# A change to a kernel

A Trainium2 kernel in Tile. Each change is traced through the code before it is run; then its result is given, and at the end why.

## The inputs

From the reference program:

~~~python
D_MODEL = 1024
BATCH = 1
SEQ = 512
DEPTH = 1
DEC_BATCH = 1
DEC_SEQ = 64
PAST_LEN = 1024
CHUNK = 64
D_MIX = D_MODEL
N_HEADS = 8
HEAD_DIM = 64
ATTN_DIM = N_HEADS * HEAD_DIM
IDX_HEADS = 8
IDX_DIM = 64
TOPK_MAX = 256
CONV_DIM = D_MIX - ATTN_DIM
CONV_WIDTH = 31
D_FF = 4 * D_MODEL
Q_BLOCK = CHUNK
EPS = 1e-6
NEG_INF = -1e30
PROJ_SIZES = (ATTN_DIM, ATTN_DIM, ATTN_DIM, IDX_HEADS * IDX_DIM, IDX_DIM, IDX_HEADS, CONV_DIM, CONV_DIM)
PROJ_DIM = int(sum(PROJ_SIZES))
PROJ_SPLITS = tuple(int(v) for v in np.cumsum(PROJ_SIZES)[:-1])
kernel_name = "hybrid_dsa_conformer_stream_step"
_drawn_inputs = setup_inputs
def setup_inputs(seed: int = 0) -> dict:
    key = jax.random.key(seed)
    ks = jax.random.split(key, 24)
    nrm = lambda k, shape, scale: jax.random.normal(k, shape, jnp.float32) * scale
    return {
        "x_prompt": nrm(ks[0], (BATCH, SEQ, D_MODEL), 1.0),
        "x_sample": nrm(ks[1], (DEC_BATCH, DEC_SEQ, D_MODEL), 1.0),
        "c_prompt": nrm(ks[2], (BATCH, D_MODEL), 1.0),
        "c_sample": nrm(ks[3], (DEC_BATCH, D_MODEL), 1.0),
        "cache_k": nrm(ks[4], (DEPTH, DEC_BATCH, PAST_LEN, N_HEADS, HEAD_DIM), 1.0),
        "cache_v": nrm(ks[5], (DEPTH, DEC_BATCH, PAST_LEN, N_HEADS, HEAD_DIM), 1.0),
        "cache_kidx": nrm(ks[6], (DEPTH, DEC_BATCH, PAST_LEN, IDX_DIM), 1.0),
        "state_conv": nrm(ks[7], (DEPTH, DEC_BATCH, CONV_WIDTH - 1, CONV_DIM), 0.5),
        "w_ada": nrm(ks[8], (DEPTH, D_MODEL, 6 * D_MODEL), 0.5 * D_MODEL ** -0.5),
        "b_ada": nrm(ks[9], (DEPTH, 6 * D_MODEL), 0.02),
        "norm1_g": 1.0 + nrm(ks[10], (DEPTH, D_MODEL), 0.02),
        "w_in": nrm(ks[11], (DEPTH, D_MODEL, PROJ_DIM), D_MODEL ** -0.5),
        "conv_w": nrm(ks[12], (DEPTH, CONV_WIDTH, CONV_DIM), CONV_WIDTH ** -0.5),
        "conv_b": nrm(ks[13], (DEPTH, CONV_DIM), 0.02),
        "conv_ln_g": 1.0 + nrm(ks[14], (DEPTH, CONV_DIM), 0.02),
        "conv_ln_b": nrm(ks[15], (DEPTH, CONV_DIM), 0.02),
        "w_out": nrm(ks[16], (DEPTH, D_MIX, D_MODEL), D_MIX ** -0.5),
        "norm2_g": 1.0 + nrm(ks[17], (DEPTH, D_MODEL), 0.02),
        "w_ff1": nrm(ks[18], (DEPTH, D_MODEL, D_FF), D_MODEL ** -0.5),
        "w_ff2": nrm(ks[19], (DEPTH, D_FF, D_MODEL), D_FF ** -0.5),
        "final_g": 1.0 + nrm(ks[20], (D_MODEL,), 0.02),
    }
def setup_inputs(seed=0):
    import zlib
    import numpy as np
    out = dict(_drawn_inputs(seed))
    spreads = {}
    factors = {'cache_k': 3.119,
     'norm1_g': 2.803,
     'conv_b': 8.0,
     'conv_ln_g': 26.945,
     'conv_ln_b': 25.196,
     'norm2_g': 6.245,
     'final_g': 8.379}
    for name, (base, spread) in spreads.items():
        noise = np.random.default_rng([zlib.crc32(name.encode()), seed]).standard_normal(out[name].shape)
        drawn = base * np.exp(spread * noise) if base else spread * noise
        out[name] = __import__('jax').numpy.asarray(drawn.astype(out[name].dtype))
    for name, factor in factors.items():
        out[name] = (out[name] * factor).astype(out[name].dtype)
    return out
~~~

## The kernel

This version passes the check below. Parts that the changes do not touch are left out, as marked.

~~~python
from contextlib import ExitStack
import concourse.bass as bass
import concourse.tile as tile
from concourse import mybir
from concourse._compat import with_exitstack
FT = mybir.dt.float32
FR = mybir.dt.float32r
BF = mybir.dt.bfloat16
I32 = mybir.dt.int32
AF = mybir.ActivationFunctionType
OP = mybir.AluOpType
AX = mybir.AxisListType
D = 1024
NK = 8
SEQ, SAMP = 512, 64
TOK = SEQ + SAMP
HALF = TOK // 2
JS = (slice(0, HALF), slice(HALF, TOK))
LS = (slice(0, 320), slice(320, TOK))
LT = ((0, 128), (128, 128), (256, 64), (320, 128), (448, 128))
SEGS = (((0, HALF, 0),), ((0, SEQ - HALF, 0), (SEQ - HALF, HALF, 1)))
PAST = 1024
KEYS = PAST + SAMP
KH = KEYS // 2
CH = ((0, 512), (512, 1024), (1024, KEYS))
NKEY = (128, 256, 384, 512)
TOPS = 256
FF = 4096
NP_ = 4
KP = FF // 128 // NP_
W = 31
ADA = 10
VEC, PEC = (0, 3), (1, 2)
P = dict(PRW=30, TPE=5, CS0=43, KYW=5, TAP=2, T0=20, IDX=2, TKS=12, ATT=4, SMP=6, MOD=21, CPW=15, MODL=6, S0=4, KEYW=5, TAPW=8, SCW=14, MODW=20, QIW=6, CSW=16, TKW=9, TK2=2, TKP=2, ATW=6, SMW=6, TT=3, CN1=8, CN2=21, CN3=8, RT=3, CNW=17)
HALO = W - 1
UW = HALO + SEQ + HALO + SAMP
CW = UW - HALO
CT = CW // 3
RW = CT + 28
EPS = 1e-6
NEG = -1e30
SENT = -3e38
FMAX = 3.4028234663852886e38
BIG = 1e33
SLOPES = [2.0 ** -(h + 1) for h in range(8)]
C_Q, C_K, C_V, C_QI, C_KI, C_GA, C_GB = 0, 512, 1024, 1536, 2048, 2120, 2632
WI_SCALE = 0.3535533845424652 * 0.125
SH1, SC1, G1, SH2, SC2, G2 = range(6)
R_B, R_G1, R_G2, R_CB, R_LG, R_LB, R_N = 0, 48, 56, 64, 68, 72, 76
A, B, S = slice(0, 64), slice(64, 128), slice(SEQ, TOK)
def f(ap):
    return ap.bitcast(FT)
def pump(g, n):
    for _ in range(n):
        next(g, None)
def chain(*gs):
    for g in gs:
        yield from g
@with_exitstack
def step_kernel(ctx: ExitStack, tc: tile.TileContext, io):
    nc = tc.nc
    act, dve, pool, pe = nc.scalar, nc.vector, nc.gpsimd, nc.tensor
    def new_pool(stack, name, bufs=1):
        return stack.enter_context(tc.tile_pool(name=name, bufs=bufs, reuse_waits="tile"))
    cst = new_pool(ctx, "cst")
    wgt = new_pool(ctx, "wgt", 2)
    med = new_pool(ctx, "med", 8)
    sml = new_pool(ctx, "sml", 8)
    big = new_pool(ctx, "big", 13)
    ps = ctx.enter_context(tc.tile_pool(name="ps", bufs=1, space=bass.MemoryType.PSUM))
    def mt(shape, dt, name, tag="m", bufs=2):
        return med.tile(shape, dt, name=name, tag=tag, bufs=bufs)
    def bank(tag, bufs):
        return ps.tile([128, 512], FT, name="ps_" + tag, tag=tag, bufs=bufs)
    def p_acc():
        return bank("acc", 3)
    def p_lg():
        return bank("lg", 2)
    def p_tp():
        return bank("tp", 2)
    def p_av():
        return bank("av", 1)
    def copy_to(eng, out, in_, scale=None):
        if eng is act:
            act.activation(out, in_, AF.Copy, scale=1.0 if scale is None else scale)
        elif eng is pool:
            pool.tensor_scalar(out, in_, 1.0, 1.0, op0=OP.mult, op1=OP.mult)
        elif scale is None:
            eng.tensor_copy(out, in_)
        else:
            eng.tensor_scalar(out, in_, scale, None, op0=OP.mult)
    def sub(eng, out, a, b):
        eng.tensor_tensor(out, a, b, op=OP.subtract)
    x_p, x_s = io["x_prompt"][0], io["x_sample"][0]
    w_ada, w_in, w_out = io["w_ada"][0], io["w_in"][0], io["w_out"][0]
    w_ff1, w_ff2 = io["w_ff1"][0], io["w_ff2"][0]
    def xtile(i):
        return (x_p[128 * i:128 * i + 128], 128) if i < 4 else (x_s, SAMP)
    start = ExitStack()
    stp = new_pool(start, "start")
    rows = stp.tile([128, 128], FT, name="rows")
    crow = stp.tile([16, 128], FT, name="crow")
# ... lines 103 to 107 left out
    for i in range(5):
        src, n = xtile(i)
        t = stp.tile([128, D], FT, name=f"xtok{i}")
# ... lines 111 to 115 left out
    BLOCKS = ((0, 2), (2, 2), (4, 2), (6, 1), (7, 1))
    def load_block(b):
        f0, nf = BLOCKS[b]
        tiles = []
        for v in range(2):
            for kh in range(2):
                t = stp.tile([128, 4, 256], FT, name="ada", tag="ada", bufs=ADA)[:, :, :128 * nf]
                c0 = 1024 * v + 128 * f0
                nc.sync.dma_start(t, w_ada[512 * kh:512 * kh + 512, c0:c0 + 128 * nf].rearrange("(k p) c -> p k c", p=128))
                tiles.append(t)
        return tiles
    wraw = {}
    def load_w(name, src, r0, c0, n=128):
        raw = wgt.tile([128, NK, 128], FT, name="wraw", tag="wraw", bufs=3)
        nc.sync.dma_start(raw[:, :, :n], src[r0:r0 + 1024, c0:c0 + n].rearrange("(k p) c -> p k c", p=128))
        wraw[name] = (raw, n)
    def split_w(name, hi=None, lo=None, eng=pool):
        raw, n = wraw.pop(name)
        if hi is None:
            hi = wgt.tile([128, NK, 128], FR, name="whi", tag="whi", bufs=2)
            lo = wgt.tile([128, NK, 128], FR, name="wlo", tag="wlo", bufs=2)
        copy_to(act, hi[:, :, :n], raw[:, :, :n])
        sub(eng, lo[:, :, :n], raw[:, :, :n], f(hi[:, :, :n]))
        return hi, lo, n
    small = stp.tile([128, 2, 512], FT, name="small")
# ... lines 141 to 156 left out
    ident = cst.tile([128, 128], FT, name="ident")
    par = cst.tile([128, 128], FT, name="par")
    ones = cst.tile([128, 128], FT, name="ones")
    onec = cst.tile([128, 128], FT, name="onec")
    eps = cst.tile([128, 1], FT, name="eps")
    jp = stp.tile([128, 128], FT, name="jp")
# ... lines 163 to 172 left out
    cs = cst.tile([128, NK, 32], FT, name="cs")
    pool.memset(cs, 0.0)
    cols = cst.tile([128, 128], FT, name="cols")
    def columns():
        t = p_tp()
        pe.transpose(t[:, :16], crow, ident[:16, :16])
        for s in range(2):
            act.activation(cs[:, :, s], t[:, 8 * s:8 * s + 8], AF.Silu)
        t = p_tp()
        pe.transpose(t[:, :R_N], rows[:R_N, :], ident[:R_N, :R_N])
        copy_to(dve, cols[:, :R_N], t[:, :R_N])
    mod = cst.tile([128, 6, 2, 8], FT, name="mod")
    sel = cst.tile([128, 2, 2], FT, name="sel")
    iv = ident.rearrange("p (v h x) -> p v h x", h=2, x=32)
    dve.tensor_tensor(sel, iv[:, :, 0, 0:2], iv[:, :, 1, 0:2], op=OP.add)
    def mod_steps(g, f0, nf, operand):
# ... lines 189 to 200 left out
        for c in range(nf):
            pe.matmul(t[:, 4 * c:4 * c + 4], lhsT=m[:, 128 * c:128 * c + 128], rhs=sel, start=True, stop=True)
        r = slice(f0, f0 + nf)
        src = t[:, :4 * nf].rearrange("p (c v s) -> p v s c", v=2, s=2)
        def both(c0):
            return cols[:, None, c0:c0 + nf].to_broadcast([128, 2, nf])
        for v in range(2):
            dve.tensor_tensor(mod[:, 2 * g + v, :, r], src[:, v], both(R_B + 16 * g + 8 * v + f0), op=OP.add)
        if g != 1:
            o = mod[:, SC1 if g == 0 else SC2, :, r]
            dve.scalar_tensor_tensor(o, o, 1.0, both((R_G1 if g == 0 else R_G2) + f0), op0=OP.add, op1=OP.mult)
    ssq = cst.tile([128, 8], FT, name="ssq")
    hat = stp.tile([128, NK, TOK], FT, name="hat")
    def rms(i):
        t, n = xt[i]
        junk = mt([128, D], BF, "junk")
        r = ssq[:n, i:i + 1]
        act.activation(junk[:n], t[:n], AF.Square, accum_out=r)
        act.activation(r, r, AF.Sqrt, bias=eps[:n], scale=1.0 / D)
        dve.reciprocal(r, r)
        dve.tensor_scalar(t[:n], t[:n], r, None, op0=OP.mult)
    def turn_in(i):
        t, n = xt[i]
        for b in range(2):
            p = p_lg() if b else p_acc()
            for c in range(4):
                k = 4 * b + c
                pe.transpose(p[:, n * c:n * c + n], t[:n, 128 * k:128 * k + 128], ident[:n, :n])
            copy_to(act if b else dve, hat[:, 4 * b:4 * b + 4, 128 * i:128 * i + n],
                    p[:, :4 * n].rearrange("p (k c) -> p k c", k=4))
    hT = []
    def modulate(k):
        h = big.tile([128, 2, TOK], FR, name="h", tag="b")
        full = mt([128, TOK], FT, "hfull")
        for s, r in ((0, slice(0, SEQ)), (1, S)):
            a, b = mod[:, SC1, s, k:k + 1], mod[:, SH1, s, k:k + 1]
            act.activation(h[:, 0, r], hat[:, k, r], AF.Identity, scale=a, bias=b)
            dve.tensor_scalar(full[:, r], hat[:, k, r], a, b, op0=OP.mult, op1=OP.add)
        sub(dve, h[:, 1, :], full, f(h[:, 0, :]))
        hT.append(h)
    def mm3(out, w, src, cs_, first, last):
        hi, lo = w
        pe.matmul(out, lhsT=hi, rhs=src[:, 0, cs_], start=first, stop=False)
        pe.matmul(out, lhsT=hi, rhs=src[:, 1, cs_], start=False, stop=False)
        pe.matmul(out, lhsT=lo, rhs=src[:, 0, cs_], start=False, stop=last)
    behind = [None]
    raws, ready, side, flags = [], [], [], set()
    def w_cols(c0):
        return w_in[:, c0:c0 + 128].rearrange("(k p) c -> p k c", p=128)
    def w_rows(hf, mm):
        return w_out[512 * hf:512 * hf + 512, 256 * mm:256 * mm + 256].rearrange("(k p) c -> p k c", p=128)
    def f_rows(src, r0, c0):
        return src[r0:r0 + 1024, c0:c0 + 128].rearrange("(k p) c -> p k c", p=128)
    order = [w_cols(C_QI + 128 * p) for p in range(4)]
    for c in (1, 2, 3):
        order += [w_cols(C_GB + 128 * c), w_cols(C_GA + 128 * c)]
    for p in range(4):
        order += [w_cols(c0 + 128 * p) for c0 in (C_V, C_K, C_Q)]
    order += [w_rows(hf, mm) for hf in (1, 0) for mm in range(4)]
    for part in range(NP_):
        order += [f_rows(w_ff1, 0, 128 * (KP * part + m)) for m in range(KP)]
        order += [f_rows(w_ff2, 128 * KP * part, 128 * m) for m in range(NK)]
    stay = []
    def fetch():
        if order:
            raw = wgt.tile([128, 1024], FT, name="wraw", tag="wraw", bufs=3)
            src = order.pop(0)
            nc.sync.dma_start(raw.rearrange("p (k c) -> p k c", k=src.shape[1]), src)
            raws.append(raw)
    def split():
        if raws:
            raw = raws.pop(0)
            hi, lo = stay.pop(0)() if len(stay) > len(raws) + len(order) else [
                wgt.tile([128, 1024], FR, name=nm, tag=nm, bufs=2) for nm in ("whi", "wlo")]
            for c in (slice(0, 512), slice(512, 1024)):
                copy_to(act, hi[:, c], raw[:, c])
                behind[0] = pool.tensor_tensor(lo[:, c], raw[:, c], f(hi[:, c]), op=OP.subtract).ins
            ready.append((hi, lo))
    def take():
        fetch()
        w = ready.pop(0)
        split()
        return w
    def spawn(g, wait=1):
        side.append([wait, g])
    def tick():
        for e in list(side):
            e[0] -= 1
            if e[0] <= 0:
                try:
                    e[0] = next(e[1]) or 1
                except StopIteration:
                    side.remove(e)
    def until(cond):
        while not cond():
            tick()
    def mtile(evac):
        hi, lo = take()
        for j in range(2):
            t = p_acc()
            for k in range(NK):
                c = slice(128 * k, 128 * k + 128)
                mm3(t[:, :HALF], (hi[:, c], lo[:, c]), hT[k], JS[j], k == 0, k == NK - 1)
                tick()
            evac(j, t[:, :HALF], JS[j])
    def evac_stack(dst, scale):
        def go(j, p, cs_):
            copy_to(act, dst[A, 0, cs_], p[A], scale)
            copy_to(act, dst[B, 1, cs_], p[B], scale)
            for o, s, hi in ((dst[B, 0, cs_], A, dst[A, 0, cs_]), (dst[A, 1, cs_], B, dst[B, 1, cs_])):
                if scale is None:
                    sub(dve, o, p[s], f(hi))
                else:
                    dve.scalar_tensor_tensor(o, p[s], scale, f(hi), op0=OP.mult, op1=OP.subtract)
        return go
    kiw = mt([128, TOK], FT, "kiw")
    kip = big.tile([128, 2, TOK], FR, name="kip", tag="b")
    def evac_ki(j, p, cs_):
        copy_to(dve, kiw[:72, cs_], p[:72])
        copy_to(act, kip[A, 0, cs_], p[A])
        copy_to(act, kip[B, 0, cs_], p[A])
        sub(dve, kip[A, 1, cs_], p[A], f(kip[A, 0, cs_]))
        sub(dve, kip[B, 1, cs_], p[A], f(kip[A, 0, cs_]))
    banks = []
    fw = {}
    def first_w(m, eng):
        hl = [stp.tile([128, NK, 128], FR, name=f"fw{m}{z}") for z in range(2)]
        fw[m] = split_w(("ki", "gb0", "ga0")[m], *hl, eng=eng)
    def front(b):
        f0, nf = BLOCKS[b]
        g = mod_steps(0, f0, nf, lambda v, kh, kk: ada[b][2 * v + kh][:, kk, :])
        next(g)
        yield
        pump(g, 1)
        for k in range(f0, f0 + nf):
            modulate(k)
            yield
    def products(k, *ms):
        h = hT[k]
        for i in ((0, 1), (2,)):
            for m in ms:
                hi, lo, n = fw[m]
                for j in range(2):
                    t = banks[2 * m + j][:n, :HALF]
                    for z in i:
                        w, x = ((hi, 0), (lo, 0), (hi, 1))[z]
                        pe.matmul(t, lhsT=w[:, k, :n], rhs=h[:, x, JS[j]], start=k + z == 0, stop=k == NK - 1 and z == 2)
    cw = cst.tile([128, 4, W], FT, name="cw")
    us = cst.tile([128, 4, 32], FT, name="us")
    wcol = cst.tile([128, 128], FT, name="wcol")
    i4 = cst.tile([128, 32], FT, name="i4")
# ... lines 352 to 372 left out
    for i in range(5):
# ... lines 374 to 377 left out
        turn_in(i)
    def step(*todo):
        if not banks:
            banks.extend([p_acc(), p_acc(), p_acc(), p_lg(), p_lg(), p_av()])
        for e in todo:
            if isinstance(e, int):
                next(fr[e])
            else:
                products(*e)
# ... lines 387 to 400 left out
    ckr = big.tile([128, 8, 2, 64], FT, name="ckr", tag="b")
# ... lines 402 to 413 left out
    drm = mid.enter_context(tc.tile_pool(name="drm", bufs=1, space=bass.MemoryType.DRAM))
    def dt_(shape, dt, name):
        return mdp.tile(shape, dt, name=name, tag="d", bufs=7)
    def conv_pe(c):
# ... lines 418 to 420 left out
        ud = drm.tile([128, UW + 4], FT, name="ud", tag="ud", bufs=2)
# ... lines 422 to 440 left out
    yc = [mdp.tile([128, CW], FT, name=f"yc{c}") for c in range(4)]
    def glu_evac(c):
        u[c] = mdp.tile([128, UW + 4], FT, name="u", tag="u", bufs=4)
# ... lines 444 to 448 left out
        def evac_gb(j, p, cs_):
            act.activation(sig[:, cs_], p, AF.Sigmoid)
        def evac_ga(j, p, cs_):
            for a, b, s in SEGS[j]:
                o = HALO + HALF * j + a + HALO * s
                dve.tensor_tensor(u[c][:, o:o + b - a], p[:, a:b], sig[:, HALF * j + a:HALF * j + b], op=OP.mult)
        return evac_gb, evac_ga
    def conv_state(c):
        t = p_tp()
        for s, o in enumerate((SEQ, SEQ + HALO + SAMP)):
            pe.transpose(t[:HALO, 128 * s:128 * s + 128], u[c][:, o:o + HALO], ident)
        m = mt([128, 2, 128], FT, "cso")
        copy_to(act, m[:HALO], t[:HALO, :256].rearrange("p (s x) -> p s x", s=2))
        for s, nm in enumerate(("conv_prompt", "conv_sample")):
            nc.sync.dma_start(io[nm][0, 0][:, 128 * c:128 * c + 128], m[:HALO, s])
        yield
    def glu(c):
        evac_gb, evac_ga = glu_evac(c)
        mtile(evac_gb)
        mtile(evac_ga)
        spawn(conv_state(c), P["CSW"])
        flags.add(("glu", c))
    def conv_taps(c):
        for j in range(W):
            src, w = u[c][:, j:j + CW], cw[:, c, j:j + 1]
            if j == 0:
                dve.tensor_scalar(yc[c], src, w, cols[:, R_CB + c:R_CB + c + 1], op0=OP.mult, op1=OP.add)
            else:
                dve.scalar_tensor_tensor(yc[c], src, w, yc[c], op0=OP.mult, op1=OP.add)
            yield
# ... lines 479 to 482 left out
    qi = [big.tile([128, 2, TOK], FR, name="qi", tag="b") for _ in range(4)]
    diag = mdp.tile([128, 12, 128], FR, name="diag")
    kiwt = mdp.tile([128, 5, 72], FT, name="kiwt")
    wsc = mdp.tile([128, 4, 8], FT, name="wsc")
    wss = mdp.tile([128, 4], FT, name="wss")
    kic = [dt_([128, 1024], FR, "kic") for _ in range(2)]
    score = [None] + [mdp.tile([128, 512], FT, name="score", tag="pT", bufs=4)[:, :NKEY[i]] for i in (1, 2, 3)]
    dm = [mdp.tile([128, NKEY[i]], FR, name=f"dm{i}") for i in range(4)]
# ... lines 491 to 514 left out
    def bump():
        qdone[0] += 1
        yield
    def scores():
        qis = dt_([128, 4, 2, SAMP], FR, "qis")
        sacc = dt_([128, KEYS], FT, "sacc")
        sful.append(big.tile([128, KH], FT, name="sful", tag="b"))
# ... lines 522 to 551 left out
        def total():
            for a, b, bank_ in ((0, 512, p_lg), (512, KH, p_tp)):
                t = bank_()
                for s in range(2):
                    pe.matmul(t[64 * s:64 * s + 64, :b - a], lhsT=par[:, :64], rhs=sacc[:, KH * s + a:KH * s + b], start=True,
                              stop=True, tile_position=(0, 64 * s), skip_group_check=True)
                copy_to(act, sful[0][:, a:b], t[:, :b - a])
                yield 2
            spawn(topk_sample(sful[0]), 1)
# ... lines 561 to 573 left out
    def distance(i):
        n = NKEY[i]
        d = mdp.tile([128, 512], FT, name="dist", tag="pr", bufs=2)[:, :n]
        with tc.issue_after(behind[0]):
            pool.iota(d, pattern=[[-1, n]], base=128 * i, channel_multiplier=1, allow_small_or_imprecise_dtypes=True)
        act.activation(d, d, AF.Abs)
        return d
    last = [None]
    def topk_prompt():
        def steps(*ts):
            m8 = [sml.tile([128, 8], FT, name="m8", tag="m8") for _ in ts]
            for m, i in zip(m8, ts):
                dve.max(m, score[i])
            for m, i in zip(m8, ts):
                last[0] = dve.match_replace(score[i], m, score[i], SENT).ins
        def penalty(i):
            n = NKEY[i]
            pen = mt([128, 512], FT, "pen")
            dve.tensor_scalar(pen[:, :n], score[i], SENT, BIG, op0=OP.not_equal, op1=OP.mult)
            last[0] = dve.tensor_tensor(dm[i], pen[:, :n], distance(i), op=OP.add).ins
            flags.add(("dm", i))
# ... lines 595 to 604 left out
    bits = mdp.tile([128, 16, 3], I32, name="bits")
    low = [29, 27, 25, 24] + list(range(22, -1, -2))
    dms = []
    def topk_sample(sful):
        sg = mdp.tile([128, 24], FT, name="sg")
# ... lines 610 to 613 left out
        dms.append(big.tile([128, KEYS], FR, name="dms", tag="b"))
        gc = mdp.tile([128, 2, KH], BF, name="gc", tag="sp", bufs=1)
        eq, cum = gc[:, 0], gc[:, 1].bitcast(mybir.dt.int16)
        def swap(dst, src):
            for o, i in ((A, B), (B, A)):
                dve.tensor_scalar(dst[o], src[i], -1.0, None, op0=OP.mult)
        def count(thr, op):
            dve.tensor_scalar(cum, sful, thr, 0.0, op0=op, op1=OP.add, accum_out=cnt)
            swap(oth, cnt)
            sub(dve, cnt, cnt, oth)
# ... lines 624 to 668 left out
    qbd = mdp.tile([128, 4, 2, 128], FR, name="qbd")
    ksn = mdp.tile([128, 4, 2, SAMP], FR, name="ksn")
    vsn = mdp.tile([SAMP, 512], FT, name="vsn")
    st = {}
    def qkv(p):
# ... lines 674 to 676 left out
        def evac_q(j, t, cs_):
            n = HALF if j == 0 else SEQ - HALF
            r = slice(HALF * j, HALF * j + n)
            for s, (own, oth) in enumerate(((A, B), (B, A))):
                copy_to(act, qd[s][own, 0, r], t[own, :n], 0.125)
                copy_to(act, qd[s][oth, 0, r], t[own, :n], 0.125)
                dve.scalar_tensor_tensor(qd[s][own, 1, r], t[own, :n], 0.125, f(qd[s][own, 0, r]), op0=OP.mult, op1=OP.subtract)
                copy_to(act, qd[s][oth, 1, r], f(qd[s][own, 1, r]))
                if j:
                    o = qbd[own, p, :, 64 * s:64 * s + 64]
                    copy_to(act, o[:, 0], t[own, n:HALF], 0.125)
                    dve.scalar_tensor_tensor(o[:, 1], t[own, n:HALF], 0.125, f(o[:, 0]), op0=OP.mult, op1=OP.subtract)
        def evac_k(j, t, cs_):
            n = HALF if j == 0 else SEQ - HALF
            r = slice(HALF * j, HALF * j + n)
            copy_to(act, kst[A, 0, r], t[A, :n])
            copy_to(act, kst[B, 1, r], t[B, :n])
            sub(dve, kst[B, 0, r], t[A, :n], f(kst[A, 0, r]))
            sub(dve, kst[A, 1, r], t[B, :n], f(kst[B, 1, r]))
            if j:
                copy_to(act, ksn[:, p, 0], t[:, n:HALF])
                sub(dve, ksn[:, p, 1], t[:, n:HALF], f(ksn[:, p, 0]))
            copy_to(act, kv[:, 0, cs_], t)
        def evac_v(j, t, cs_):
            copy_to(act, kv[:, 1, cs_], t)
        def tokens(z):
# ... lines 703 to 705 left out
            m = mdp.tile([128, 4, 128], FT, name="kvtok", tag="kv", bufs=2) if z else mt([128, 4, 128], FT, "ktok")
# ... lines 707 to 729 left out
    def attn_prompt(p):
# ... lines 731 to 734 left out
        mixT[p] = big.tile([128, 2, TOK], FR, name="mix", tag="b")
        units = [(i, s) for i in range(4) for s in range(2)]
        prob, probT = {}, {}
        def logits(x):
# ... lines 739 to 744 left out
            prob[x] = pt = mdp.tile([128, 512], FT, name="prob", tag="pr", bufs=2)
            m = sml.tile([128, 4], FT, name="mx", tag="mx")
# ... lines 747 to 750 left out
        def turn(x):
            i, s = units[x]
            pt, t = prob.pop(x), p_tp()
            for c in range(i + 1):
                pe.transpose(t[:, 128 * c:128 * c + 128], pt[:, 128 * c:128 * c + 128], ident)
            probT[x] = mdp.tile([128, 512], FT, name="probT", tag="pT", bufs=4)
            copy_to(act, probT[x][:, :NKEY[i]], t[:, :NKEY[i]])
        def values(i):
            av = p_av()
            pts = [probT.pop(2 * i + s) for s in range(2)]
            for c in range(i + 1):
                for s in range(2):
                    pe.matmul(av[64 * s:64 * s + 64, :128], lhsT=vt[:, c, 64 * s:64 * s + 64],
                              rhs=pts[s][:, 128 * c:128 * c + 128], start=c == 0, stop=c == i, tile_position=(0, 64 * s),
                              skip_group_check=True)
            r = slice(128 * i, 128 * i + 128)
            copy_to(act, mixT[p][:, 0, r], av[:, :128])
            sub(dve, mixT[p][:, 1, r], av[:, :128], f(mixT[p][:, 0, r]))
# ... lines 769 to 779 left out
    def attn_sample(p):
        def load(nm, c):
            t = mdp.tile([128, 4, 128], FT, name="ct", tag="ct", bufs=2)
            src = io[nm][0, 0].rearrange("(i p) h d -> p i (h d)", p=128)
            nc.sync.dma_start(t, src[:, 4 * c:4 * c + 4, 128 * p:128 * p + 128])
            return t
# ... lines 786 to 789 left out
        pt = mdp.tile([128, KEYS], FT, name="sprob", tag="sp", bufs=1)
        m = sml.tile([128, 8], FT, name="mx", tag="mx")
        kk = {2: ksn[:, p]}
        def kturn(c):
            t = p_tp()
            for i in range(4):
                pe.transpose(t[:, 128 * i:128 * i + 128], ck[c][:, i], ident)
            kk[c] = mdp.tile([128, 2, 512], FR, name="kT", tag="kT", bufs=1)
            copy_to(act, kk[c][:, 0], t)
            sub(dve, kk[c][:, 1], t, f(kk[c][:, 0]))
        def logits(c):
            a, b = CH[c]
            n = b - a
            t = p_lg()
            k = kk.pop(c)
            for x, (ql, kl) in enumerate(((0, 0), (0, 1), (1, 0))):
                pe.matmul(t[:, :n], lhsT=qbd[:, p, ql], rhs=k[:, kl], start=x == 0, stop=False)
            pe.matmul(t[:, :n], lhsT=diag[:, 8 + p, :], rhs=dms[0][:, a:b], start=False, stop=True)
            copy_to(act, pt[:, a:b], t[:, :n])
            dve.tensor_reduce(m[:, c:c + 1], t[:, :n], axis=AX.X, op=OP.max)
# ... lines 810 to 818 left out
        act.activation(pt, pt, AF.Exp, bias=m[:, 3:4], accum_out=m[:, 4:5])
# ... lines 820 to 823 left out
        for b, (a, e) in enumerate(CH):
# ... lines 825 to 829 left out
            pT = mdp.tile([128, 512], FT, name="sprobT", tag="pT", bufs=4)
# ... lines 831 to 844 left out
    def mod_rest():
        def load(g, fb):
            tl = []
            for v in range(2):
                t = mdp.tile([128, NK, 128], FT, name="ada2", tag="ada2", bufs=2)
                c0 = 2048 * g + 1024 * v + 128 * fb
                nc.sync.dma_start(t, w_ada[:, c0:c0 + 128].rearrange("(k p) c -> p k c", p=128))
                tl.append(t)
            return tl
        todo = [(g, fb) for g in (1, 2) for fb in range(8)]
# ... lines 855 to 862 left out
    def spread(acc, scale, dst, dg):
        t = p_tp()
        pe.matmul(t[:, 0:5], lhsT=ones, rhs=ones[:, 0:5], start=True, stop=True)
        for i in range(5):
            n = 128 if i < 4 else SAMP
            pe.matmul(t[:n, i:i + 1], lhsT=acc[:, 128 * i:128 * i + n], rhs=ones[:, 0:1], start=True, stop=True)
        r = sml.tile([128, 8], FT, name="rs", tag="rs", bufs=2)[:, :5]
        act.activation(r, t[:, :5], AF.Sqrt, bias=eps, scale=scale)
        dve.reciprocal(r, r)
        dgv = dg.rearrange("p (i c) -> p i c", i=5)
        dve.tensor_tensor(dgv, ident[:, None, :].to_broadcast([128, 5, 128]), r[:, :, None].to_broadcast([128, 5, 128]), op=OP.mult)
        yield P["CN3"]
        ta, tb = p_tp(), p_tp()
        pe.matmul(ta, lhsT=ones, rhs=dg[:, :SEQ], start=True, stop=True)
        pe.matmul(tb[:, :SAMP], lhsT=ones, rhs=dg[:, SEQ:TOK], start=True, stop=True)
        copy_to(act, dst[:, :SEQ], ta)
        copy_to(act, dst[:, S], tb[:, :SAMP])
        yield
    mixC = []
    def conv_norm():
        while "taps" not in flags:
            yield
        sm = mdp.tile([128, UW + 4], FT, name="csum", tag="u", bufs=4)
# ... lines 886 to 889 left out
        YR = ((0, SEQ, 0), (SEQ, TOK, SEQ + HALO))
# ... lines 891 to 893 left out
        s2 = mdp.tile([128, UW + 4], FT, name="csq", tag="u", bufs=4)
# ... lines 895 to 908 left out
    def mix_conv():
        for c in range(4):
            m = big.tile([128, 2, TOK], FR, name="mixc", tag="b")
            copy_to(act, m[:, 0], yc[c][:, :TOK])
            sub(dve, m[:, 1], yc[c][:, :TOK], f(m[:, 0]))
            mixC.append(m)
    x1 = []
    def residual_in():
        for _ in range(4):
            x1.append(big.tile([128, 2, TOK], FT, name="x1", tag="b"))
        todo = [(b, i) for b in range(2) for i in range(5)]
        xs = []
        def load():
            if todo:
                b, i = todo.pop(0)
                src, n = xtile(i)
                t = dt_([128, 512], FT, "xre")
                nc.sync.dma_start(t[:n], src[:, 512 * b:512 * b + 512])
                xs.append((t, n))
# ... lines 928 to 941 left out
    def residual(t, r, m, g):
        xm = x1[m // 2][:, m % 2]
        for s, a, b in ((0, r.start, min(r.stop, SEQ)), (1, max(r.start, SEQ), r.stop)):
            if a < b:
                dve.scalar_tensor_tensor(xm[:, a:b], t[:, a - r.start:b - r.start], mod[:, g, s, m:m + 1], xm[:, a:b],
                                         op0=OP.mult, op1=OP.add)
    def out_half(src, done):
        late = []
        for mm in range(4):
# ... lines 951 to 965 left out
    def prepare():
# ... lines 967 to 977 left out
        for p in range(4):
            for s in range(2):
                r = slice(64 * s, 64 * s + 64)
                pool.tensor_scalar(diag[r, 8 + p, :], ident[r], -SLOPES[2 * p + s], 1.0, op0=OP.mult, op1=OP.mult)
        yield
    def samples():
        for p in range(4):
            yield from attn_sample(p)
    def convs_pe():
        for c in PEC:
            while "scores" not in flags or ("glu", c) not in flags:
                yield
            yield 8
            yield from conv_pe(c)
    def convs():
        taps = [conv_taps(c) for c in range(4)]
        yield P["S0"]
        for _ in range(P["T0"]):
            next(taps[0])
            yield P["TPE"]
        while "prompt" not in flags:
            yield
        for c in VEC:
            for _ in range(W - P["T0"] if c == 0 else W):
                with tc.issue_after(last[0]):
                    next(taps[c])
                yield P["TAP"]
        flags.add("taps")
    with tc.manual_schedule(engines={mybir.EngineType.PE}):
# ... lines 1007 to 1023 left out
        for p in range(4):
            qkv(p)
        until(lambda: "norm" in flags)
        mix_conv()
        spawn(residual_in())
        out_half(mixC, lambda m, j: None)
        until(lambda: not side)
    mid.close()
    late = ctx.enter_context(ExitStack())
    ffp = new_pool(late, "ff")
    def ft_(shape, dt, name):
        return ffp.tile(shape, dt, name=name, tag="d", bufs=21)
    mlp = ExitStack()
    mlp.enter_context(tc.manual_schedule(engines={mybir.EngineType.PE, mybir.EngineType.Activation, mybir.EngineType.DVE,
                                                  mybir.EngineType.Pool}))
    act.activation(ssq[:, 7:8], eps, AF.Sqrt)
    s2 = ft_([128, TOK], FT, "s2x")
    h2 = [ft_([128, 2, TOK + 2], FR, "h2") for _ in range(NK)]
    for m, h in enumerate(h2):
        copy_to(act, h[:, 0, TOK:], mod[:, SH2, :, m])
    for m, h in enumerate(h2):
        sub(dve, h[:, 1, TOK:], mod[:, SH2, :, m], f(h[:, 0, TOK:]))
    owed = []
    def settle():
        while owed:
            owed.pop(0)()
    def norm2(m, j):
        xm, h, r = x1[m // 2][:, m % 2], h2[m], JS[j]
        settle()
        q = p_tp()[:, :HALF]
        segs = [(slice(HALF * j + o, HALF * j + e), mod[:, SC2, s, m:m + 1]) for o, e, s in SEGS[j]]
        for c, a in segs:
            act.activation(h[:, 0, c], xm[:, c], AF.Copy, scale=a)
        act.activation(q, xm[:, r], AF.Square)
        def rest():
            for c, a in segs:
                dve.scalar_tensor_tensor(h[:, 1, c], xm[:, c], a, f(h[:, 0, c]), op0=OP.mult, op1=OP.subtract)
            if m == 0:
                copy_to(dve, s2[:, r], q)
            else:
                dve.tensor_tensor(s2[:, r], q, s2[:, r], op=OP.add)
        owed.append(rest)
    out_half(mixT, norm2)
    settle()
    rbc = ft_([128, TOK], FT, "rbc")
    dg = ft_([128, 640], FT, "dg2")
    turns = [0]
    def p_ff():
        turns[0] += 1
        return (p_av, p_lg, p_lg, p_acc, p_acc, p_acc)[turns[0] % 6]()
    def weight():
        return [w.rearrange("p (k c) -> p k c", k=NK) for w in take()]
    def group(t, w, src, r, ks):
        for k in ks:
            mm3(t, (w[0][:, k], w[1][:, k]), src[k], r, k == 0, k == NK - 1)
    FRONT, LAST = range(NK - 1), range(NK - 1, NK)
    JX = (slice(0, HALF), slice(HALF, TOK + 2))
    def ff1(ts, parts=(range(NK),)):
        w = weight()
        for ks in parts:
            for j in (1, 0):
                if j not in ts:
                    ts[j] = p_ff()[:, :HALF + 2 * j]
                group(ts[j], w, h2, JX[j], ks)
            yield
    def ff1_evac(ts):
        a = ft_([128, 2, TOK], FR, "a")
        z = mt([128, TOK], FT, "z")
        bs = sml.tile([128, 2], FT, name="bs", tag="bs")
        copy_to(dve, bs, ts[1][:, HALF:HALF + 2])
        def half(j):
            r, q = JS[j], ts[j][:, :HALF]
            dve.tensor_tensor(z[:, r], q, rbc[:, r], op=OP.mult)
            settle()
            for o, e, s in SEGS[j]:
                y = z[:, HALF * j + o:HALF * j + e]
                act.activation(y, y, AF.Relu, bias=bs[:, s:s + 1])
            act.activation(q, z[:, r], AF.Square)
            def rest():
                copy_to(dve, a[:, 0, r], q)
                sub(dve, a[:, 1, r], q, f(a[:, 0, r]))
            owed.append(rest)
        half(1)
        half(0)
        return a
    def first_layer(part):
        a_ = []
        if part == 0:
            t0, t1 = {}, {}
            g = ff1(t0, (FRONT, LAST))
            scales = spread(s2, 1.0 / D, rbc, dg)
            next(g)
            pump(scales, 1)
            pump(g, 2)
            pump(ff1(t1), 2)
            pump(scales, 2)
            a_ += [ff1_evac(t0), ff1_evac(t1)]
        while len(a_) < KP:
            t = {}
            pump(ff1(t), 2)
            a_.append(ff1_evac(t))
        settle()
        return a_
    def second_layer(ws, ms, a_, rs):
        gs = [(m, r, p_ff()[:, :r.stop - r.start]) for m in ms for r in rs]
        for m, r, t in gs:
            group(t, ws[m], a_, r, FRONT)
        for m, r, t in gs:
            group(t, ws[m], a_, r, LAST)
            residual(t, r, m, G2)
    for part in range(NP_ - 1):
        a_ = first_layer(part)
        for m in range(NK):
            ws = {m: weight()}
            if m == 0:
                second_layer(ws, (m,), a_, JS[::-1])
            else:
                for r in JS:
                    t = p_ff()[:, :HALF]
                    group(t, ws[m], a_, r, range(NK))
                    residual(t, r, m, G2)
    def kept(m):
        if m < 4:
            return [big.tile([128, 1024], FR, name="wl", tag="b") for _ in range(2)]
        return [ft_([128, 1024], FR, "wl") for _ in range(2)]
    stay += [lambda m=m: kept(m) for m in range(NK)]
    a_ = first_layer(NP_ - 1)
    fg = ft_([128, D], FT, "fg")
    g = io["final_g"]
    nc.sync.dma_start(fg, bass.AP(tensor=g.tensor, offset=g.offset, ap=[[0, 128], [1, D]]))
    fs = cst.tile([128, 5, 8], FT, name="fs")
    def final(i, o, n, ks, y, p):
        t = p()
        w = 128 * len(ks)
        for c, k in enumerate(ks):
            pe.transpose(t[:n, 128 * c:128 * c + 128], x1[k // 2][:, k % 2, o:o + n], ident)
        r = slice(128 * ks[0], 128 * ks[0] + w)
        dve.tensor_tensor(y[:n, r], t[:n, :w], fg[:n, r], op=OP.mult)
        junk = mt([128, 512], FT, "junk2")
        act.activation(junk[:n, :w], t[:n, :w], AF.Square, accum_out=fs[:n, i, ks[0] // 2:ks[0] // 2 + 1])
    def finish(i0, i1, ys):
        n = LT[i0][1]
        v = fs[:n, i0:i1]
        dve.tensor_reduce(v[:, :, 4:5], v[:, :, :4], axis=AX.X, op=OP.add)
        act.activation(v[:, :, 5:6], v[:, :, 4:5], AF.Sqrt, bias=eps[:n], scale=1.0 / D)
        dve.reciprocal(v[:, :, 6:7], v[:, :, 5:6])
        for i, y in zip(range(i0, i1), ys):
            o = LT[i][0]
            dve.tensor_scalar(y[:n, :512], y[:n, :512], fs[:n, i, 6:7], None, op0=OP.mult)
            act.activation(y[:n, 512:], y[:n, 512:], AF.Copy, scale=fs[:n, i, 6:7])
            for c in (slice(0, 512), slice(512, D)):
                if o < SEQ:
                    nc.sync.dma_start(io["y_prompt"][0, o:min(o + n, SEQ), c], y[:min(n, SEQ - o), c])
                if o + n > SEQ:
                    nc.sync.dma_start(io["y_sample"][0, :, c], y[SEQ - o:n, c])
    pool.memset(fs, 0.0)
    ws = [weight(), weight()]
    second_layer(ws, (0, 1), a_, LS[:1])
    for m in range(2, NK):
        ws.append(weight())
        t = p_ff()[:, :320]
        group(t, ws[m], a_, LS[0], range(NK))
        residual(t, LS[0], m, G2)
    ys = [big.tile([128, D], FT, name="y", tag="b") for _ in range(2)]
    for m in range(NK):
        t = p_ff()[:, :TOK - 320]
        group(t, ws[m], a_, LS[1], range(NK))
        residual(t, LS[1], m, G2)
        if m < 3:
            o, n = LT[m]
            y = ft_([128, D], FT, "y")
            final(m, o, n, (0, 1, 2, 3), y, p_lg)
            final(m, o, n, (4, 5, 6, 7), y, p_tp)
            finish(m, m + 1, (y,))
        for ks in ((0, 1, 2, 3), (4, 5, 6), (7,)):
            if ks[-1] == m:
                for i, p in ((3, p_lg), (4, p_tp)):
                    final(i, *LT[i], ks, ys[i - 3], p)
    finish(3, 5, ys)
    mlp.close()
_INS = ["x_prompt", "x_sample", "c_prompt", "c_sample", "cache_k", "cache_v", "cache_kidx", "state_conv", "w_ada",
        "b_ada", "norm1_g", "w_in", "conv_w", "conv_b", "conv_ln_g", "conv_ln_b", "w_out", "norm2_g", "w_ff1",
        "w_ff2", "final_g"]
_OUTS = [("y_prompt", (1, 512, 1024)), ("y_sample", (1, 64, 1024)), ("k_prompt", (1, 1, 512, 8, 64)),
# ... lines 1208 to 1210 left out
def kernel(**inputs):
# ... lines 1212 to 1216 left out
    for name in _INS:
# ... lines 1218 to 1221 left out
        io[name] = nc.dram_tensor(name, a.shape, mybir.dt.from_np(a.dtype), kind="ExternalInput").ap()
    for name, shape in _OUTS:
        io[name] = nc.dram_tensor(name, shape, FT, kind="ExternalOutput").ap()
    with tile.TileContext(nc) as tc:
        step_kernel(tc, io)
    r = run_bass_kernel_spmd(nc, [arrays], core_ids=[0])
    return tuple(r.results[0][name] for name, _ in _OUTS)
~~~

## The check

Each version is built for the chip and then run in the instruction-level simulator with its race detector on. The run must end, and the outputs must be finite and agree with the reference within bounds. A version can fail by a data race, a semaphore race, a deadlock, NaN or inf, wrong values, a read of memory that it has not written, or a refusal by the build. The simulator fills memory that was never written with NaN and refuses most reads of bytes that still belong to an earlier tile. Tile gives a tile its slot at its first write; tiles of one tag take their slots in the order in which the code first writes them, while other ready work may be reordered; a deadlock over slots is found when the kernel is built.

## Change 1, to the kernel above

~~~diff
--- before.py
+++ after.py
@@ -261,9 +261,9 @@
         order += [f_rows(w_ff1, 0, 128 * (KP * part + m)) for m in range(KP)]
         order += [f_rows(w_ff2, 128 * KP * part, 128 * m) for m in range(NK)]
     stay = []
-    def fetch():
+    def fetch(home=None):
         if order:
-            raw = wgt.tile([128, 1024], FT, name="wraw", tag="wraw", bufs=3)
+            raw = home() if home else wgt.tile([128, 1024], FT, name="wraw", tag="wraw", bufs=3)
             src = order.pop(0)
             nc.sync.dma_start(raw.rearrange("p (k c) -> p k c", k=src.shape[1]), src)
             raws.append(raw)
@@ -1032,7 +1032,7 @@
     late = ctx.enter_context(ExitStack())
     ffp = new_pool(late, "ff")
     def ft_(shape, dt, name):
-        return ffp.tile(shape, dt, name=name, tag="d", bufs=21)
+        return ffp.tile(shape, dt, name=name, tag="d", bufs=23)
     mlp = ExitStack()
     mlp.enter_context(tc.manual_schedule(engines={mybir.EngineType.PE, mybir.EngineType.Activation, mybir.EngineType.DVE,
                                                   mybir.EngineType.Pool}))
@@ -1106,22 +1106,163 @@
         half(1)
         half(0)
         return a
-    def first_layer(part):
-        a_ = []
-        if part == 0:
-            t0, t1 = {}, {}
-            g = ff1(t0, (FRONT, LAST))
-            scales = spread(s2, 1.0 / D, rbc, dg)
-            next(g)
-            pump(scales, 1)
-            pump(g, 2)
-            pump(ff1(t1), 2)
-            pump(scales, 2)
-            a_ += [ff1_evac(t0), ff1_evac(t1)]
+    full = [None] * 4
+    OPS = ("11", "12", "22", "s1", "s2", "s3", "s4")
+    ops = {}
+    def normalize(i):
+        full[i] = ft_([128, 2, TOK], FT, "full")
+        for z in range(2):
+            m, y = i + 4 * z, full[i][:, z]
+            dve.tensor_tensor(y, x1[m // 2][:, m % 2], rbc, op=OP.mult)
+            for r, s in ((slice(0, SEQ), 0), (S, 1)):
+                act.activation(y[:, r], y[:, r], AF.Identity, scale=mod[:, SC2, s, m:m + 1], bias=mod[:, SH2, s, m:m + 1])
+    def operands():
+        for n, o in enumerate(OPS):
+            ops[o] = [big.tile([128, 2, TOK], FR, name="op", tag="b") if 2 * n + e < 9 else ft_([128, 2, TOK], FR, "op")
+                      for e in range(2)]
+        for i in range(4):
+            a11, a21 = full[i][:, 0, JS[0]], full[i][:, 0, JS[1]]
+            a12, a22 = full[i][:, 1, JS[0]], full[i][:, 1, JS[1]]
+            t = ft_([128, 4, HALF], FT, "sums")
+            c = slice(HALF * (i % 2), HALF * (i % 2) + HALF)
+            def put(o, src):
+                x = ops[o][i // 2]
+                copy_to(act, x[:, 0, c], src)
+                sub(dve, x[:, 1, c], src, f(x[:, 0, c]))
+            dve.tensor_tensor(t[:, 0], a21, a22, op=OP.add)
+            sub(dve, a21, a11, a21)
+            sub(dve, t[:, 1], t[:, 0], a11)
+            sub(dve, t[:, 2], a12, t[:, 1])
+            yield
+            put("11", a11)
+            put("12", a12)
+            yield
+            put("22", a22)
+            put("s3", a21)
+            yield
+            put("s1", t[:, 0])
+            put("s2", t[:, 1])
+            put("s4", t[:, 2])
+            yield
+    pairs, blocks = {}, {}
+    def sums(q, n):
+        if n == 0:
+            pairs[q] = raws.pop(0), raws.pop(0), ft_([128, 2, 512], FT, "wsum")
+        b0, b1, t = pairs[q]
+        b11, b21, b12, b22 = b0[:, :512], b0[:, 512:], b1[:, :512], b1[:, 512:]
+        out, x, y = ((t[:, 0], b12, b11), (t[:, 1], b22, t[:, 0]), (b12, b22, b12), (b21, b21, t[:, 1]))[n]
+        sub(dve, out, x, y)
+    def block(g):
+        q, b = g // 7, g % 7
+        b0, b1, t = pairs[q]
+        src = (b0[:, :512], t[:, 1], b0[:, 512:], b1[:, :512], t[:, 0], b0[:, 512:], b1[:, 512:])[b]
+        nm = ("whi", "wlo")[g % 2]
+        w = blocks[g] = wgt.tile([128, 1024], FR, name=nm, tag=nm, bufs=2).rearrange("p (z c) -> p z c", z=2)
+        copy_to(act, w[:, 0], src)
+        return lambda eng: sub(eng, w[:, 1], src, f(w[:, 0]))
+    MOVING = ("11", "s2", "12", "s3", "s1", "22", "s4")
+    def early(n):
+        if n == 0:
+            sums(0, 0)
+            sums(0, 1)
+            for g in range(2):
+                block(g)(dve)
+        else:
+            sums(0, 2)
+    def made(q, a, r):
+        act.activation(q, q, AF.Relu)
+        act.activation(q, q, AF.Square)
+        copy_to(act, a[:, 0, r], q)
+        owed.append(lambda: sub(dve, a[:, 1, r], q, f(a[:, 0, r])))
+    def fast_layer():
+        a_ = [None] * KP
+        end = 7 * (KP // 2)
+        for g in range(end + 1):
+            q, s = g // 7, g % 7
+            if g < end:
+                if s in (0, 1, 4):
+                    bank_ = p_ff()[:, :HALF]
+                    if s == 0:
+                        old, bk = (bk if q else None), {}
+                    bk["abxxc"[s]] = bank_
+                t = bk["ababcbc"[s]]
+                w, x = blocks.pop(g), ops[MOVING[s]]
+                for k in range(4):
+                    c = slice(128 * k, 128 * k + 128)
+                    r = slice(HALF * (k % 2), HALF * (k % 2) + HALF)
+                    for n, (z, y) in enumerate(((0, 0), (0, 1), (1, 0))):
+                        pe.matmul(t, lhsT=w[:, z, c], rhs=x[k // 2][:, y, r], start=s in (0, 1, 4) and k + n == 0,
+                                  stop=k == 3 and n == 2, skip_group_check=True)
+            if g == end:
+                old = bk
+            todo = [block(h) for h in ((2, 3) if g == 0 else (g + 3,)) if h < end]
+            settle()
+            if s == 0 and g:
+                dve.tensor_tensor(old["c"], old["c"], old["u2"], op=OP.add)
+                made(old["c"], a_[2 * q - 1], JS[0])
+            if g == end:
+                break
+            if s == 1:
+                bk["y"] = mt([128, 2, HALF], FT, "y3")
+                copy_to(act, bk["y"][:, 0], bk["a"])
+                sums(q, 3)
+            if s == 2:
+                bk["u2"] = mt([128, 2, HALF], FT, "u2")[:, 0]
+                dve.tensor_tensor(bk["u2"], bk["b"], bk["y"][:, 0], op=OP.add)
+            if s == 3:
+                a_[2 * q] = ft_([128, 2, TOK], FR, "a")
+                made(bk["a"], a_[2 * q], JS[0])
+            if s == 4:
+                dve.tensor_tensor(bk["y"][:, 1], bk["b"], bk["y"][:, 0], op=OP.add)
+            if s == 5:
+                a_[2 * q + 1] = ft_([128, 2, TOK], FR, "a")
+                bk["d"] = p_ff()[:, :HALF]
+                dve.tensor_tensor(bk["d"], bk["c"], bk["y"][:, 1], op=OP.add)
+                made(bk["d"], a_[2 * q + 1], JS[1])
+            if s == 6:
+                dve.tensor_tensor(bk["b"], bk["b"], bk["y"][:, 0], op=OP.add)
+                made(bk["b"], a_[2 * q], JS[1])
+            for w in todo:
+                w(dve if s in (0, 2, 5) and w is todo[0] else pool)
+            if q + 1 < KP // 2 and s in (3, 4, 6):
+                sums(q + 1, {3: 0, 4: 1, 6: 2}[s])
+            if s == 4:
+                fetch()
+                if q < KP // 2 - 2:
+                    fetch(spare)
+            if q == KP // 2 - 1 and s == 5:
+                split()
+        settle()
+        return a_
+    def spare():
+        return ft_([128, 1024], FT, "wraw2")
+    def weight2(m):
+        if m < NK - 2:
+            return weight()
+        fetch()
+        fetch(spare)
+        w = ready.pop(0)
+        if m == NK - 2:
+            split()
+        else:
+            early(0)
+        return [v.rearrange("p (k c) -> p k c", k=NK) for v in w]
+    def first_layer():
+        t0, t1 = {}, {}
+        g = ff1(t0, (FRONT, LAST))
+        scales = spread(s2, 1.0 / D, rbc, dg)
+        next(g)
+        pump(scales, 1)
+        pump(g, 2)
+        pump(ff1(t1), 2)
+        pump(scales, 2)
+        a_ = [ff1_evac(t0), ff1_evac(t1)]
         while len(a_) < KP:
             t = {}
             pump(ff1(t), 2)
             a_.append(ff1_evac(t))
+            if len(a_) in (4, 5, 6, 7):
+                normalize(len(a_) - 4)
         settle()
         return a_
     def second_layer(ws, ms, a_, rs):
@@ -1132,22 +1273,28 @@
             group(t, ws[m], a_, r, LAST)
             residual(t, r, m, G2)
     for part in range(NP_ - 1):
-        a_ = first_layer(part)
+        a_ = fast_layer() if part else first_layer()
+        prep = iter(()) if part else operands()
         for m in range(NK):
-            ws = {m: weight()}
+            ws = {m: weight2(m)}
             if m == 0:
                 second_layer(ws, (m,), a_, JS[::-1])
+                pump(prep, 1)
             else:
                 for r in JS:
                     t = p_ff()[:, :HALF]
                     group(t, ws[m], a_, r, range(NK))
                     residual(t, r, m, G2)
+                    pump(prep, 1)
+                    if m == NK - 1 and r is JS[0]:
+                        early(1)
+        pump(prep, 1)
     def kept(m):
-        if m < 4:
+        if m >= 4:
             return [big.tile([128, 1024], FR, name="wl", tag="b") for _ in range(2)]
         return [ft_([128, 1024], FR, "wl") for _ in range(2)]
     stay += [lambda m=m: kept(m) for m in range(NK)]
-    a_ = first_layer(NP_ - 1)
+    a_ = fast_layer()
     fg = ft_([128, D], FT, "fg")
     g = io["final_g"]
     nc.sync.dma_start(fg, bass.AP(tensor=g.tensor, offset=g.offset, ap=[[0, 128], [1, D]]))
@@ -1184,7 +1331,7 @@
         t = p_ff()[:, :320]
         group(t, ws[m], a_, LS[0], range(NK))
         residual(t, LS[0], m, G2)
-    ys = [big.tile([128, D], FT, name="y", tag="b") for _ in range(2)]
+    ys = [ft_([128, D], FT, "y") for _ in range(2)]
     for m in range(NK):
         t = p_ff()[:, :TOK - 320]
         group(t, ws[m], a_, LS[1], range(NK))
~~~

### Trace

1. The diff, in order.
 - `fetch(home=None)`: a raw weight may land in a tile from `home` instead of tag wraw.
 - Tag "d" of pool ff goes from 21 to 23 slots.
 - New `normalize`, `operands`, `sums`, `block`, `early`, `made`, `fast_layer`, `spare`, `weight2` touch tags b, d, m, whi, wlo and the `p_ff` banks. `first_layer` serves part 0 only.
 - The part loop pumps `prep` and calls `early(1)`.
 - `kept` swaps its pools (m>=4 in big), and `ys` moves to tag d.

2. Algebra. Is the seven-product form right? `operands` gives t0=A21+A22 (S1), a21=A11-A21 (S3), t1=S1-A11 (S2), t2=A12-S2 (S4). `sums` gives T1=B12-B11, T2=B22-T1, b12:=B22-B12 (T3), b21:=B21-T2 (-T4). Sources by b are B11,T2,B21,T3,T1,-T4,B22, and `MOVING` is 11,s2,12,s3,s1,22,s4. Bank a gets P1+P2=C11. Bank b gets P6+P7-P4, plus y0=P1, so C21. u2=P1+P6. y1=P6+P7+P1, and d=P5+y1=C22. Bank c gets P5+P3, plus u2, so C12. Destinations: C11 to `a_[2q]` JS[0], C21 to `a_[2q]` JS[1], C22 to `a_[2q+1]` JS[1], C12 to `a_[2q-1]` JS[0] one q later (at g=28, q=4: `a_[7]`). All eight tiles get both halves.

3. Are intermediate bank values caught in time? y0 copies a at s=1, after P1 and before s=2. u2 reads b at s=2, before s=3. y1 reads b at s=4, before s=5. d reads c at s=5, before s=6. The tracked dependencies put PE behind each read. `start` is true only at s 0,1,4 with k+n==0. The Trainium skill says later matmuls without the first flag add where the bit is set, and that VectorE and ScalarE writes leave the bits alone; each bank holds one group, so the sums add.

4. In-place weight changes. Does `sums(q,3)` overwrite B21 before block 2 reads it? Block 2 is copied and subtracted at g=0 (q=0) or g=7q-1; `sums(q,3)` follows at s=1, and block 5 is made at s=2 and reads -T4. T3: `early(1)` or s=6 of q-1 writes b12; block 3 is made at g=0 or 7q. Block 7(q+1) is made at s=4, after `sums(q+1,0)` at s=3; block +1 at s=5 after `sums(q+1,1)` at s=4. Every source exists.

5. Raw queue. The lines that prime it are left out. Assume two raws and one ready, which three wraw and two whi slots suggest. Before m=6: raws [w7,n0]. m=6 adds n1 and spare n2, splits w7. m=7 adds n3 and spare n4; `early(0)` takes n0,n1, leaving [n2,n3,n4]. q0: s3 takes n2,n3, s4 adds n5,n6. q1: takes n4,n5, adds n7 and f0 (spare). q2: takes n6,n7, adds f1. q3: adds f2, and s5 splits f0. State is again two raws and one ready. With one raw instead, the same walk gives [n0,n1], then [n2,n3], and ends with one raw. Either depth pairs the right tiles.

6. wraw slots: n0,n1,n3; n5 and n7 take freed ones; f1,f2,f3 next. Three suffice. whi/wlo: block g+3 needs the slot of g-1, whose matmuls precede those of g. At `early(0)`, blocks 0 and 1 take w6's pair while w7 holds the other. At g=26 in parts 1 and 2, f0 takes the slots of blocks 24 and 25. No PE instruction needed for a release lies behind one that waits on it.

7. Tag d, 23 slots. Part 0's layer: h2 8, a 8, full 4, rbc 1, s2x 1, dg 1 = 23 even with nothing freed. During `operands`: a 8, full 4, op 5 (indices 9 to 13), sums 1, two spares, wsum 1 = 21. Part 3 at g=26: a 8, op 5, wsum at most 2, n6, f0, wl 2 = 19. End: a 8, wl 8, fg, ys 2, y 3 = 22. No slot cycle.

8. Tag b, 13 slots: x1 4 + op 9 = 13; mixT has been read by then. The wl tiles of m>=4 are 8, with x1 12; they are first written after `fast_layer` is over. Tag m: y3 lives s1 to s6, u2 s2 to the next s0; two slots.

9. Space. Big 13*4608=59904; ff 23*4640=106720; wgt 7*4096=28672; med 6656; sml 832; visible cst about 5.8 KB. Sum about 209 KB in decimal units against about 208 KiB (about 212,800 bytes), about 4 KB clear. Hidden constants cannot be summed.

10. PSUM rotation. Four `p_ff` calls per q over six banks: c1 reuses a0, d1 reuses b0 (settled at q1 s0), a2 reuses c0 or d0 (both settled by q1 s1). DVE adds have one PSUM input each. Pool works only on `w` and raw tiles, all in SBUF. FR operands are written as FR by ACT, DVE or Pool.

11. Does `normalize` see x1 before part 0's residual? It runs at len(a_) 4 to 7, inside `first_layer`, and rbc was completed by `pump(scales, 2)`. It applies rbc, SC2 and SH2, which equals the old scaled product plus bias. The old Relu and Square remain in `made`.

12. Does `operands` finish? Four iterations with four yields make 16 segments. Pumps: 1 at m=0, 14 for m=1..7, 1 after: 16. All seven operand pairs have every column half written, i%2 and i//2 matching k.

13. `kept`: at f0's split raws+order is 7 and stay is 8, so kept(0); the next split sees 6 against 7. `split` in part 2 sees an empty stay. `old` is guarded at q=0; `todo` is empty at g 25 to 27. Rounding: three-term splits with one level of differences add a small error; no cancellation of large terms appears in these magnitudes.

14. Weighing: no fault was found. The riskiest access is the in-place `b21` rewrite, closed by block 2 being finished one trip before `sums(q,3)`. Next is bank b being read while its group is reopened, closed by the tracked DVE read. Remaining doubt lies in unseen priming lines, the space of hidden constants, and tolerance. The forecast is a pass.

Verdict before the run: it passes the check (chance of passing: 83 in 100).

### Result

The version passed the check.

## Why change 1 passed

A near version deadlocked:

~~~text
DeadlockException: Deadlock detected!
Tile wraw_7371 (needed by I-7372, InstDMACopy from kernel.py::268) is waiting for a slot of tag 'wraw' (without tag= or offset=, a tile's tag is its name) of pool 'wgt' (bufs=3); all of that tag's slots are held by wraw_7042, wraw_7186, wraw_7322.
Tile u2_7285 (needed by I-7286, InstTensorTensor from kernel.py::1209) is waiting for a slot of tag 'u2' (without tag= or offset=, a tile's tag is its name) of pool 'ff' (bufs=1); all of that tag's slots are held by u2_7143.
If the tiles on a line above must be live at the same time, raise bufs= for their tag or give some of them another tag.
  line 1370, in kernel: with tile.TileContext(nc) as tc:
~~~

From that version to this one:

~~~diff
--- before.py
+++ after.py
@@ -1194,4 +1194,6 @@
                         pe.matmul(t, lhsT=w[:, z, c], rhs=x[k // 2][:, y, r], start=s in (0, 1, 4) and k + n == 0,
                                   stop=k == 3 and n == 2, skip_group_check=True)
+            if g == end:
+                old = bk
             todo = [block(h) for h in ((2, 3) if g == 0 else (g + 3,)) if h < end]
             settle()
@@ -1202,9 +1204,9 @@
                 break
             if s == 1:
-                bk["y"] = ffp.tile([128, 2, HALF], FT, name="y3", tag="y3", bufs=1)
+                bk["y"] = mt([128, 2, HALF], FT, "y3")
                 copy_to(act, bk["y"][:, 0], bk["a"])
                 sums(q, 3)
             if s == 2:
-                bk["u2"] = ffp.tile([128, HALF], FT, name="u2", tag="u2", bufs=1)
+                bk["u2"] = mt([128, 2, HALF], FT, "u2")[:, 0]
                 dve.tensor_tensor(bk["u2"], bk["b"], bk["y"][:, 0], op=OP.add)
             if s == 3:
~~~

The easiest place to break was the last column block. `old` is set inside `if g < end`, and only at s = 0, so its last setting there is at g = 21, where it becomes the q = 2 dictionary. At g = 28 the fold `dve.tensor_tensor(old["c"], old["c"], old["u2"], op=OP.add)` needs the q = 3 dictionary. The added `if g == end:` / `old = bk` supplies it.

Without that line, the q = 2 `u2` and bank c are still read at g = 28, long after q = 3 must write its own `u2` at s = 2. With `bufs=1` the q = 3 tile waits for a slot whose last reader comes behind it. The message fits this: `u2_7285` waits and `u2_7143` holds the only slot, likely q = 3 and q = 2. The blocked `wraw_7371` is likely downstream.

Moving the tiles to `mt` is not the cure. With the right `old`, one slot is enough, because `u2` is read at the next s = 0 and rewritten at s = 2. With the wrong `old`, two shared slots would still stall at q = 3 (not run). The rule comes from the code and the message: a slot is free only after its tile's last access, here a read. The build stopped there, so no program was made.

On a chip. No chip run of this version is shown, and a pass in the simulator leaves that open.

The trace in hindsight. The forecast was right. Steps 2 to 4 decided it: the seven products, bank capture and in-place weight order recount correctly. The real danger was passed over. Step 2 names "g=28, q=4: `a_[7]`" and step 13 notes "`old` is guarded at q=0", but neither asks which dictionary `old` holds at g = 28; `old = bk` is never quoted.

Step 10 is false in "Pool works only on `w` and raw tiles": block 4 of each q is made at s = 1 with `pool` and reads `t[:, 0]` of `wsum`, which is also in SBUF, so nothing breaks. Step 14's "one trip before" holds only for q = 0: for q >= 1 block 2 is made at g = 7q - 1 and `sums(q, 3)` comes at g = 7q + 1, two trips later, so the order still holds.

Step 5 rested on assumed priming. Step 13's "no cancellation of large terms" was a guess. The pass settles space, slots and tolerance for this check.

To carry over. When a software-pipelined loop finishes a block's work one trip late, trace the extra final trip: check that the carried reference is advanced there too, since a stale one reads the previous block's tiles and can hold their slots into a deadlock.
